# A change to a kernel

A Trainium2 kernel in raw Bass. Each change is traced through the code before it is run; then its result is given, and at the end why.

## The inputs

From the reference program:

~~~python
D_MODEL = 2048
BATCH = 1
SEQ = 256
DEPTH = 2
CHUNK = 64
N_MIXERS = 3
N_RWKV = (DEPTH + 2) // N_MIXERS
N_RET = (DEPTH + 1) // N_MIXERS
N_MLSTM = DEPTH // N_MIXERS
NORM_EPS = 1e-6
RW_HEAD = 64
RW_HEADS = D_MODEL // RW_HEAD
RW_DECAY_LORA = max(32, int(round(1.8 * D_MODEL ** 0.5 / 32)) * 32)
RW_AAA_LORA = max(32, int(round(1.8 * D_MODEL ** 0.5 / 32)) * 32)
RW_MV_LORA = max(32, int(round(1.3 * D_MODEL ** 0.5 / 32)) * 32)
RW_GATE_LORA = max(32, int(round(0.6 * D_MODEL ** 0.8 / 32)) * 32)
RW_GN_EPS = 64e-5
RET_HEADS = 8
RET_DK = D_MODEL // RET_HEADS
RET_DV = 2 * D_MODEL // RET_HEADS
ROPE_BASE = 10000.0
ML_HEADS = 4
ML_DQK = D_MODEL // 2 // ML_HEADS
ML_DV = D_MODEL // ML_HEADS
ML_GATE_CAP = 15.0
D_FF = -(-8 * D_MODEL // (3 * 256)) * 256
kernel_name = 'hybrid_rwkv7_retention_mlstm_trunk'
F32 = jnp.float32
~~~

The reference program's inputs, by name, type and shape:

~~~text
x: float32 [1, 256, 2048]
positions: int32 [1, 256]
norm_mix: float32 [2, 2048]
norm_ffn: float32 [2, 2048]
norm_final: float32 [2048]
rw_mu: float32 [1, 6, 2048]
rw_w_rkv: float32 [1, 3, 2048, 2048]
rw_w0: float32 [1, 2048]
rw_w1: float32 [1, 2048, 96]
rw_w2: float32 [1, 96, 2048]
rw_a0: float32 [1, 2048]
rw_a1: float32 [1, 2048, 96]
rw_a2: float32 [1, 96, 2048]
rw_g1: float32 [1, 2048, 256]
rw_g2: float32 [1, 256, 2048]
rw_k_k: float32 [1, 2048]
rw_k_a: float32 [1, 2048]
rw_r_k: float32 [1, 32, 64]
rw_ln_w: float32 [1, 2048]
rw_ln_b: float32 [1, 2048]
rw_w_o: float32 [1, 2048, 2048]
rw_v0: float32 [1, 2048]
rw_v1: float32 [1, 2048, 64]
rw_v2: float32 [1, 64, 2048]
ret_w_in: float32 [1, 2048, 12288]
ret_gn_w: float32 [1, 4096]
ret_w_out: float32 [1, 4096, 2048]
ml_w_in: float32 [0, 2048, 6152]
ml_b_if: float32 [0, 8]
ml_hn_w: float32 [0, 2048]
ml_w_out: float32 [0, 2048, 2048]
ffn_w1: float32 [2, 2048, 5632]
ffn_w3: float32 [2, 2048, 5632]
ffn_w2: float32 [2, 5632, 2048]
~~~

## The kernel

This version passes the check below. Parts that the changes do not touch are left out, as marked.

~~~python
from contextlib import ExitStack
import numpy as np
import concourse.bass as bass
from concourse import mybir
ALU = mybir.AluOpType
ACT = mybir.ActivationFunctionType
AX_X = mybir.AxisListType.X
F32 = mybir.dt.float32
F32R = mybir.dt.float32r
I32 = mybir.dt.int32
P = 128
T = 256
D = 2048
# ... lines 14 to 16 left out
CHUNK = 64
NC = T // CHUNK
# ... lines 19 to 27 left out
PAIRS = D // P
# ... lines 29 to 40 left out
for _name, _n in (("ident", P), ("ones", P), ("head_ones", P), ("ident2", 64), ("pair_mask", 2), ("strict_mask", 64),
# ... lines 42 to 44 left out
TABLE_WIDTH = _col
def shape_table():
# ... lines 47 to 56 left out
    put("ident2", s[:, None] == tt[None, :])
    pair = half[:, None] == np.arange(2)[None, :]
# ... lines 59 to 69 left out
def trunk_program(nc, x, positions, norm_mix, norm_ffn, norm_final, rw_mu, rw_w_rkv, rw_w0, rw_w1, rw_w2,
                  rw_a0, rw_a1, rw_a2, rw_g1, rw_g2, rw_k_k, rw_k_a, rw_r_k, rw_ln_w, rw_ln_b, rw_w_o,
                  ret_w_in, ret_gn_w, ret_w_out, ffn_w1, ffn_w3, ffn_w2, table, out):
    units = {}
    total = 0
    for name, n in (("decay", 2), ("rate", 2), ("key", 16), ("rec", 16), ("val", 16), ("gate", 4), ("rw_out", DT),
                    ("up0", 8 * UP_BLOCKS), ("down0", FT), ("ret", 12 * RET_HEADS), ("ret_out", 2 * DT),
                    ("up1", 8 * UP_BLOCKS), ("down1", FT)):
        units[name] = total
        total += n
    w1s = [ffn_w1[l].rearrange("(kt p) n -> p kt n", p=P) for l in range(2)]
    w3s = [ffn_w3[l].rearrange("(kt p) n -> p kt n", p=P) for l in range(2)]
    w2s = [ffn_w2[l].rearrange("(kt p) n -> p kt n", p=P) for l in range(2)]
    ret_in = ret_w_in[0].rearrange("(kt p) n -> p kt n", p=P)
    ret_out = ret_w_out[0].rearrange("(kt p) n -> p kt n", p=P)
    x_dram = x[0].rearrange("(tt p) n -> p tt n", p=P)
    out_dram = out[0].rearrange("(tt p) n -> p tt n", p=P)
    base = 16512
    KB = 1024
    def place(name, shape, offset, dtype=F32):
        return nc.alloc_sbuf_tensor_at(name, shape, dtype, offset=base + offset)
    x_res = place("x_res", [P, DT, T], 0)
    raw = place("raw", [P, 2, UNIT], 16 * KB)
    w_hi = place("w_hi", [P, 2, UNIT], 32 * KB, F32R)
    w_lo = place("w_lo", [P, 2, UNIT], 48 * KB, F32R)
    x_hi = place("x_hi", [P, DT, T], 64 * KB, F32R)
    x_lo = place("x_lo", [P, DT, T], 80 * KB, F32R)
    work = place("work", [P, 2, 4, T], 96 * KB)
    small = 104 * KB
    tab_cols = TABLE_COLS["ret_decay"][0]
    tab = place("tab", [P, tab_cols], small)
    small += 4 * tab_cols + 28
    small -= small % 32
    prm = place("prm", [P, PARAM_BLOCKS * P], small)
    small += 4 * PARAM_BLOCKS * P
    rstd = place("rstd", [P, T], small)
    rvar = place("rvar", [P, T], small + KB)
    rvar_at = small + KB
    small += 2 * KB
    zone = small + (-small) % 32
    hid_hi = place("hid_hi", [P, FT, T], zone, F32R)
    hid_lo = place("hid_lo", [P, FT, T], zone + 44 * KB, F32R)
    x_rows = place("x_rows", [P, 2, D], zone)
    param_rows = place("param_rows", [P, PARAM_BLOCKS, P], zone + 16 * KB)
    out_rows = place("out_rows", [P, 2, D], zone)
    ret_hi = place("ret_hi", [P, 2 * DT, T], zone, F32R)
    ret_lo = place("ret_lo", [P, 2 * DT, T], zone + 32 * KB, F32R)
    z = zone + 64 * KB
    ret_decay = place("ret_decay", [P, RET_HEADS, T], z)
    cos = place("cos", [P, T], z + 8 * KB)
    sin = place("sin", [P, T], z + 9 * KB)
    qk_rot = place("qk_rot", [P, 2, 2, T], z + 10 * KB)
    v_rows = place("v_rows", [P, 2, RET_DV], z + 14 * KB)
    probs = place("probs", [P, 3 * P], z + 18 * KB)
    silu_g = place("silu_g", [P, 4, T], z + 20 * KB)
    y_head = place("y_head", [P, 4, T], z + 24 * KB)
    assert base + z + 28 * KB <= nc.sbuf_usable_end and base + zone + 88 * KB <= nc.sbuf_usable_end
    pos_i = place("pos_i", [P, T], z + 14 * KB, I32)
    rot_a, rot_b, rot_c, rot_d = (work[:, k // 2, 2 * (k % 2):2 * (k % 2) + 2] for k in range(4))
    h_in = place("h_in", [P, DT, T + 1], zone)
    out_gate = place("out_gate", [P, DT, T], zone)
    quad_at = zone + 4 * DT * (T + 1)
    quad = place("quad", [P, 4, DT, T], quad_at)
    att_hi = place("att_hi", [P, DT, T], quad_at, F32R)
    att_lo = place("att_lo", [P, DT, T], quad_at + 16 * KB, F32R)
    solve_t = place("solve_t", [P, 1024], quad_at + 32 * KB)
    bonus = place("bonus", [P, DT, T], quad_at + 32 * KB)
    inv_at = quad_at + 64 * KB
    assert base + inv_at + 16 * KB <= nc.sbuf_usable_end
    prep_t = place("prep_t", [P, 4, T], inv_at)
    b_wide = place("b_wide", [P, 2, NC, 2, 64], inv_at + 4 * KB)
    tri_rows = place("tri_rows", [P, 2, NC, 64], inv_at + 8 * KB)
    tri = place("tri", [P, 64, 64], inv_at)
    inv_t = place("inv_t", [P, PAIRS * NC, 64], inv_at)
    lora_hi = place("lora_hi", [P, 1, T], inv_at + 12 * KB, F32R)
    lora_lo = place("lora_lo", [P, 1, T], inv_at + 13 * KB, F32R)
    glora_hi = place("glora_hi", [P, 2, T], 96 * KB, F32R)
    glora_lo = place("glora_lo", [P, 2, T], 98 * KB, F32R)
    chunk_decay = place("chunk_decay", [P, PAIRS, NC], rvar_at)
# ... lines 149 to 163 stand in the diff
    y_scale = place("y_scale", [P, 64, 2], scan_at + 10 * KB)
    def const(name):
        c, n = TABLE_COLS[name]
        return tab[:, c:c + n]
    def param(name, tile):
        r, _ = PARAM_ROWS[name]
        return prm[:, r + tile:r + tile + 1]
    ident, ones = const("ident"), const("ones")
    with ExitStack() as ctx:
        def sem(name):
            return ctx.enter_context(nc.semaphore(name))
        acc = ctx.enter_context(nc.psum_tensor("acc", [P, 8, 512], F32))
        w_loaded = [sem("w_loaded0"), sem("w_loaded1")]
        hi_done = sem("hi_done")
        lo_done = sem("lo_done")
        unit_used = sem("unit_used")
        tables_in = sem("tables_in")
        rows_in = sem("rows_in")
        params_t = sem("params_t")
        params_ready = sem("params_ready")
        x_turned = sem("x_turned")
        x_ready = sem("x_ready")
        norm_sq = sem("norm_sq")
        norm_stat = sem("norm_stat")
        norm_var = sem("norm_var")
        norm_eps_added = sem("norm_eps_added")
        norm_rstd = sem("norm_rstd")
        hn_ready = sem("hn_ready")
        hn_hi = sem("hn_hi")
        hn_lo = sem("hn_lo")
        up_free = sem("up_free")
        silu_done = sem("silu_done")
        hid_hi_done = sem("hid_hi_done")
        hid_lo_done = sem("hid_lo_done")
        out_turned = sem("out_turned")
        out_ready = sem("out_ready")
        out_stored = sem("out_stored")
        pos_in = sem("pos_in")
        decay_in = sem("decay_in")
        rope_step = sem("rope_step")
        rope_sin = sem("rope_sin")
        rope_ready = sem("rope_ready")
        rot_mul = sem("rot_mul")
        rot_done = sem("rot_done")
        v_evac = sem("v_evac")
        silu_g_done = sem("silu_g_done")
        scores_done = sem("scores_done")
        probs_done = sem("probs_done")
        y_done = sem("y_done")
        y_evac = sem("y_evac")
        mean_done = sem("mean_done")
        centred = sem("centred")
        y_sq = sem("y_sq")
        var_done = sem("var_done")
        y_eps_added = sem("y_eps_added")
        y_var = sem("y_var")
        y_rstd = sem("y_rstd")
        y_scaled = sem("y_scaled")
        gated = sem("gated")
        ret_hi_done = sem("ret_hi_done")
        ret_lo_done = sem("ret_lo_done")
        def load_unit(sp, n, src, shape, off=0, parts=P):
            if n >= 2:
                sp.wait_ge(lo_done, n - 1 + off)
            dst = raw[0:parts, n % 2, 0:shape[0] * shape[1]].rearrange("p (k n) -> p k n", k=shape[0])
            sp.dma_start(dst, src).then_inc(w_loaded[n % 2], 16)
        def split_hi(act, n, off=0, parts=P, width=UNIT):
            act.wait_ge(w_loaded[n % 2], 16 * (n // 2 + 1) + 8 * off)
            if n >= 2:
                act.wait_ge(unit_used, n - 1 + off)
            nc.scalar.activation(w_hi[0:parts, n % 2, 0:width], raw[0:parts, n % 2, 0:width],
                                 ACT.Copy).then_inc(hi_done, 1)
        def split_lo(dve, n, off=0, parts=P, width=UNIT):
            dve.wait_ge(hi_done, n + 1 + off)
            nc.vector.tensor_tensor(w_lo[0:parts, n % 2, 0:width], raw[0:parts, n % 2, 0:width],
                                    w_hi[0:parts, n % 2, 0:width].bitcast(F32), ALU.subtract).then_inc(lo_done, 1)
        def unit_product(pe, n, shape, xs, tile_out, first, last, off=0, parts=P):
# ... lines 241 to 255 left out
        def bank_tile(b, f):
            if isinstance(b, int):
# ... lines 258 to 274 left out
        def norm_dve(dve, q):
            dve.wait_ge(norm_stat, 4 * q + 4)
            nc.vector.tensor_scalar(rvar[:], acc[:, 7, 0:T], 1.0 / D, NORM_EPS, ALU.mult,
                                    ALU.add).then_inc(norm_eps_added, 1)
# ... lines 279 to 287 left out
        def fill_act(act, i):
            for j in range(4):
                act.wait_ge(hn_ready, 4 * i + j + 1)
                nc.scalar.activation(x_hi[:, 4 * j:4 * j + 4], work[:, j % 2], ACT.Copy).then_inc(hn_hi, 1)
# ... lines 292 to 304 left out
        def up_sp(sp, l):
            n0 = units[f"up{l}"]
            with sp.Fori(0, UP_BLOCKS) as i:
# ... lines 308 to 310 left out
        def up_act(act, l):
# ... lines 312 to 330 left out
            def hidden_hi(i):
                act.wait_ge(up_free, UP_BLOCKS * l + 2 + i)
                nc.scalar.activation(hid_hi[:, bass.ds(4 * i, 4), :], work[:, 1], ACT.Copy).then_inc(hid_hi_done, 1)
            block(0, False)
            with act.Fori(1, UP_BLOCKS) as i:
# ... lines 336 to 338 left out
        def up_dve(dve, l):
# ... lines 340 to 364 left out
            with dve.Fori(1, UP_BLOCKS) as i:
# ... lines 366 to 368 left out
        def up_pe(pe, l, fill):
            n0 = units[f"up{l}"]
            with pe.Fori(0, UP_BLOCKS) as i:
                pe.wait_ge(up_free, UP_BLOCKS * l + i)
                for u in range(8):
                    pe.wait_ge(hn_lo, 4 * fill + u % 4 + 1)
                    bank = (i % 2) * 4 + 2 * (u // 4)
                    unit_product(pe, n0 + u, (4, 512), x_tiles(4 * (u % 4)), lambda f: bank_tile(bank, f),
                                 u % 4 == 0, u % 4 == 3, off=8 * i)
        def out_sp(sp, stage, w, kt):
            for b in range(2):
                n0 = units[stage] + b * kt // 2
                with sp.Fori(0, kt // 4) as j:
# ... lines 382 to 384 left out
        def out_act(act, stage, kt):
            for b in range(2):
                n0 = units[stage] + b * kt // 2
                with act.Fori(0, kt // 4) as j:
                    for u in range(2):
                        split_hi(act, n0 + u, off=2 * j)
        def out_dve(dve, stage, kt):
            n0 = units[stage]
            def add(b):
                for g in range(2):
# ... lines 395 to 397 left out
                    bank = 4 * (1 - b) + 2 * g
                    nc.vector.tensor_tensor(o, acc[:, bank:bank + 2], o, ALU.add).then_inc(x_ready, 1)
            with dve.Fori(0, kt // 4) as j:
# ... lines 401 to 405 left out
            add(0)
            with dve.Fori(1, kt // 4) as j:
                for u in range(2):
                    split_lo(dve, n1 + u, off=2 * j)
            add(1)
        def out_pe(pe, stage, hi, lo, kt, before_block, before_last):
            for b in range(2):
                n0 = units[stage] + b * kt // 2
                bank = 4 * (1 - b)
                def pair(j, first, last):
                    for u in range(2):
                        def xs(k):
                            if isinstance(j, int):
# ... lines 419 to 421 left out
                        off, n = (0, n0 + 2 * j + u) if isinstance(j, int) else (2 * j, n0 + u)
                        unit_product(pe, n, (2, 1024), xs, lambda f: bank_tile(bank, f), first and u == 0,
# ... lines 424 to 426 left out
                with pe.Fori(1, kt // 4 - 1) as j:
# ... lines 428 to 441 left out
        for _ in range(3):
            e = 2.0 ** (7 - int(np.floor(np.log2(rest))))
            parts_2pi.append(float(np.floor(rest * e) / e))
            rest -= parts_2pi[-1]
        parts_2pi.append(float(np.float32(rest)))
        def rope_dve(dve):
            step = 0
            def then(ins):
                nonlocal step
                step += 1
                ins.then_inc(rope_step, 1)
                dve.wait_ge(rope_step, step)
# ... lines 454 to 457 left out
            then(nc.vector.tensor_scalar(turns, ang, 1.0 / TWO_PI, 1.5 * 2.0 ** 23, ALU.mult, ALU.add))
            then(nc.vector.tensor_scalar(turns, turns, 1.5 * 2.0 ** 23, None, ALU.subtract))
            for c in parts_2pi:
                then(nc.vector.scalar_tensor_tensor(out=ang, in0=turns, scalar=-c, in1=ang, op0=ALU.mult, op1=ALU.add))
# ... lines 462 to 465 left out
            nc.vector.tensor_scalar(cos[:], half, -2.0, 1.0, ALU.mult, ALU.add).then_inc(rope_ready, 1)
        rope_steps = 5 + len(parts_2pi)
        def rope_act(act):
            act.wait_ge(x_ready, 4 * (norm_of["ret"] + 1))
            act.dma_start(pos_i[:], positions.to_broadcast([P, T])).then_inc(pos_in, 16)
# ... lines 471 to 474 left out
            nc.scalar.activation(rot_c[:, 0], rot_b[:, 0], ACT.Sin, scale=0.5).then_inc(rope_sin, 1)
        n_ret = units["ret"]
        def ret_sp(sp):
            with sp.Fori(0, RET_HEADS) as h:
# ... lines 479 to 485 left out
        def ret_pe(pe, fill):
# ... lines 487 to 550 left out
            with pe.Fori(1, RET_HEADS) as h:
# ... lines 552 to 558 left out
        def ret_act(act):
# ... lines 560 to 563 left out
            def take_y(h):
                act.wait_ge(y_done, 1 + h)
                act.wait_ge(gated, h)
                nc.scalar.activation(two_banks(y_head[:]), acc[:, 6:8], ACT.Copy).then_inc(y_evac, 1)
# ... lines 568 to 573 left out
            def take_v(h):
                act.wait_ge(unit_used, n_ret + 8 + 12 * h)
                act.wait_ge(y_done, h)
                nc.scalar.activation(v_rows[:], acc[:, 2:4], ACT.Copy).then_inc(v_evac, 1)
            def high(h):
                act.wait_ge(gated, 1 + h)
                nc.scalar.activation(ret_hi[:, bass.ds(4 * h, 4), :], work[:, 1], ACT.Copy).then_inc(ret_hi_done, 1)
# ... lines 581 to 606 left out
            with act.Fori(1, RET_HEADS) as h:
# ... lines 608 to 614 left out
        def ret_dve(dve):
            def rotate(h, behind):
# ... lines 617 to 622 left out
                c2 = cos[:].rearrange("p (a t) -> p a t", a=1).to_broadcast([P, 2, T])
                s2 = sin[:].rearrange("p (a t) -> p a t", a=1).to_broadcast([P, 2, T])
                nc.vector.tensor_tensor(rot_a, first, c2, ALU.mult)
                nc.vector.tensor_tensor(rot_b, second, s2, ALU.mult)
                nc.vector.tensor_tensor(rot_c, first, s2, ALU.mult)
# ... lines 628 to 630 left out
                nc.vector.tensor_tensor(qk_rot[:, :, 1, :], rot_c, rot_d, ALU.add).then_inc(rot_done, 1)
# ... lines 632 to 637 left out
            def centre(h):
                dve.wait_ge(mean_done, 1 + h)
                mean = acc[:, 6, 0:T]
                for f in range(4):
                    last = nc.vector.scalar_tensor_tensor(out=y_head[:, f], in0=mean, scalar=-1.0 / RET_DV,
                                                          in1=y_head[:, f], op0=ALU.mult, op1=ALU.add)
                last.then_inc(centred, 1)
            def variance(h):
                dve.wait_ge(var_done, 1 + h)
                dve.wait_ge(y_rstd, h)
                nc.vector.tensor_scalar(rvar[:], acc[:, 6, T:2 * T], 1.0 / RET_DV, NORM_EPS, ALU.mult,
                                        ALU.add).then_inc(y_eps_added, 1)
                dve.wait_ge(y_eps_added, 1 + h)
                nc.vector.reciprocal(rvar[:], rvar[:]).then_inc(y_var, 1)
            def gate(h):
                dve.wait_ge(y_rstd, 1 + h)
                r0, _ = PARAM_ROWS["ret_gn_w"]
                for f in range(4):
                    gain = prm[:, r0 + 4 * h + f:r0 + 4 * h + f + 1] if isinstance(h, int) else prm[:, bass.ds(4 * h + (r0 + f), 1)]
# ... lines 657 to 690 left out
            with dve.Fori(1, RET_HEADS) as h:
# ... lines 692 to 698 left out
        DECAY_SCALE = float(np.exp(-0.5))
        GROUPS = PAIRS * NC
# ... lines 701 to 741 left out
        m_mm = sem("m_mm")
        m_done = sem("m_done")
        kbv_done = sem("kbv_done")
        x_mm = sem("x_mm")
        x_done = sem("x_done")
        u_mm = sem("u_mm")
        u_done = sem("u_done")
        y_mm = sem("y_mm")
        y_taken = sem("y_taken")
        s_mm = sem("s_mm")
        dec_done = sem("dec_done")
        s_done = sem("s_done")
# ... lines 754 to 770 left out
        def param4(name, i, k):
            r, _ = PARAM_ROWS[name]
            if isinstance(i, int):
# ... lines 774 to 779 left out
        def rwkv_sp(sp):
            lora_sp(sp, n_dec, rw_w1[0], rw_w2[0])
            lora_sp(sp, n_rate, rw_a1[0], rw_a2[0])
            for name in ("key", "rec", "val"):
                w = rw_w_rkv[0, W_ROW[name]].rearrange("(kt p) n -> p kt n", p=P)
                with sp.Fori(0, 4) as i:
# ... lines 786 to 794 left out
        def mix_group(dve, name):
            i, mu = fill_of[name], MU[name]
            def group(j):
# ... lines 798 to 800 left out
                for k in range(4):
                    last = nc.vector.scalar_tensor_tensor(out=work[:, j % 2, k], in0=work[:, j % 2, k],
                                                          scalar=param("rw_mu", DT * mu + 4 * j + k),
                                                          in1=h_in[:, 4 * j + k, 1:T + 1], op0=ALU.mult, op1=ALU.add)
# ... lines 805 to 820 left out
        def lora_split_act(act, dst, src, which):
            act.wait_ge(lora_act, which + 1)
            nc.scalar.activation(dst, src, ACT.Copy).then_inc(lora_hi_done, 1)
        def lora_act_stage(act, n, which, first_func, bias_name, slot):
# ... lines 825 to 831 left out
            for kt in range(DT):
                ins = nc.scalar.activation(quad[:, slot, kt, :], bank_tile(0, kt), ACT.Sigmoid, bias=param(bias_name, kt))
# ... lines 834 to 838 left out
        def blocks_pe(pe, name, behind_unit=None):
            n0 = units[name]
            with pe.Fori(0, 4) as i:
                pe.wait_ge(block_free, BLOCKS_BEFORE[name] + i)
                for u in range(4):
                    pe.wait_ge(hn_lo, 4 * fill_of[name] + u + 1)
                    bank = (i % 2) * 2
                    unit_product(pe, n0 + u, (4, 512), x_tiles(4 * u), lambda f: bank_tile(bank, f), u == 0, u == 3,
# ... lines 847 to 851 left out
        def prep_act(act, i, part):
# ... lines 853 to 859 left out
            else:
                act.wait_ge(kk_step, 3 * i + 3)
                nc.scalar.activation(work[:, 1], quad[:, SLOT_R, tiles, :], ACT.Exp, scale=DECAY_SCALE).then_inc(decayed, 1)
                act.wait_ge(cum_gap, 1 + i)
                act.wait_ge(decayed, 3 * i + 1)
                nc.scalar.activation(prep_t[:], prep_t[:], ACT.Exp, scale=-DECAY_SCALE).then_inc(decayed, 1)
                nc.scalar.activation(quad[:, SLOT_R, tiles, :], quad[:, SLOT_R, tiles, :], ACT.Exp,
                                     scale=-DECAY_SCALE).then_inc(decayed, 1)
# ... lines 868 to 872 left out
        def prep_dve(dve, i, part):
# ... lines 874 to 889 left out
            else:
# ... lines 891 to 896 left out
                for k in range(4):
                    last = nc.vector.tensor_scalar(prep_t[:, k], flat(quad[:, SLOT_B, bass.ds(4 * i + k, 1), :]), -1.0,
                                                   param4("rw_k_a", i, k), ALU.add, ALU.mult)
                last.then_inc(prep_step, 1)
                dve.wait_ge(prep_step, 5 * i + 3)
                nc.vector.tensor_tensor(b_t, work[:, 0], work[:, 1], ALU.mult)
                nc.vector.scalar_tensor_tensor(out=prep_t[:], in0=prep_t[:], scalar=1.0, in1=k_t, op0=ALU.add,
                                               op1=ALU.mult).then_inc(prep_step, 1)
                dve.wait_ge(decayed, 3 * i + 3)
                dve.wait_ge(prep_step, 5 * i + 4)
                nc.vector.tensor_copy(chunk_decay[:, tiles, :], quad[:, SLOT_R, tiles, CHUNK - 1:T:CHUNK])
                nc.vector.tensor_tensor(k_t, prep_t[:], work[:, 1], ALU.mult).then_inc(prep_step, 1)
                dve.wait_ge(prep_step, 5 * i + 5)
                dve.sem_inc(prep_done, 1)
        def rk_pe(pe, i):
            pe.wait_ge(rk_done, 1 + i)
            for b in range(2):
                mm = nc.tensor.matmul(acc[:, 4 + b, :], const("head_ones"), flat(work[:, 1, 2 * b:2 * b + 2]))
            mm.then_inc(rk_sum, 1)
        def tri_pool(pool):
            pool.wait_ge(tables_in, table_loads)
            mask = const("pair_mask").rearrange("p (a h b) -> p a h b", a=1, b=1).to_broadcast([P, NC, 2, 64])
            for p in range(PAIRS):
                if p == 0:
                    pool.wait_ge(prep_done, 4)
                if p >= 2:
                    pool.wait_ge(tri_mm, p - 1)
                src = quad[:, SLOT_B, p, :].rearrange("p (c a t) -> p c a t", c=NC, a=1).to_broadcast([P, NC, 2, 64])
                nc.gpsimd.tensor_tensor(b_wide[:, p % 2], src, mask, ALU.mult).then_inc(b_wide_done, 1)
                if p >= 1:
                    store(pool, p - 1)
            store(pool, PAIRS - 1)
        def store(pool, p):
            pool.wait_ge(tri_masked, p + 1)
            pool.dma_start(stacked(tri_dram, NC * p, NC), tri_rows[:, p % 2]).then_inc(tri_stored[p % 2], 16)
        def tri_pe(pe):
            for p in range(PAIRS):
                pe.wait_ge(b_wide_done, p + 1)
                if p >= 2:
                    pe.wait_ge(tri_masked, p - 1)
                for c in range(NC):
                    mm = nc.tensor.matmul(acc[:, 4 + p % 2, 64 * c:64 * c + 64], b_wide[:, p % 2, c],
                                          quad[:, SLOT_A, p, 64 * c:64 * c + 64])
                mm.then_inc(tri_mm, 1)
        def tri_dve(dve):
            mask = const("strict_mask").rearrange("p (a t) -> p a t", a=1).to_broadcast([P, NC, 64])
            for p in range(PAIRS):
                dve.wait_ge(tri_mm, p + 1)
                if p >= 2:
                    dve.wait_ge(tri_stored[p % 2], 16 * (p // 2))
                nc.vector.tensor_tensor(tri_rows[:, p % 2],
                                        acc[:, 4 + p % 2, 0:NC * 64].rearrange("p (c t) -> p c t", c=NC), mask,
                                        ALU.mult).then_inc(tri_masked, 1)
        def solve_pool(pool):
            for stored in tri_stored:
                pool.wait_ge(stored, 8 * PAIRS)
            pool.dma_start(flat(tri[:]), tri_dram).then_inc(tri_loaded, 16)
            pool.dma_start(a_dram, flat(quad[:, SLOT_A])).then_inc(tri_loaded, 16)
            pool.wait_ge(tri_loaded, 32)
            step = 0
            for u in range(1, 63):
                w = 63 - u
                t = solve_t[:, 0:u * w].rearrange("p (a b) -> p a b", a=u)
                nc.gpsimd.tensor_tensor(t, tri[:, 0:u, u:u + 1].to_broadcast([P, u, w]),
                                        tri[:, u:u + 1, u + 1:64].to_broadcast([P, u, w]), ALU.mult).then_inc(solve_step, 1)
                pool.wait_ge(solve_step, step + 1)
                nc.gpsimd.tensor_tensor(tri[:, 0:u, u + 1:64], tri[:, 0:u, u + 1:64], t, ALU.add).then_inc(solve_step, 1)
                step += 2
                pool.wait_ge(solve_step, step)
            nc.gpsimd.memset(flat(tri[:])[:, 0:4096:65], 1.0).then_inc(solve_step, 1)
            pool.wait_ge(solve_step, step + 1)
            pool.dma_start(inv_dram, flat(tri[:])).then_inc(inv_stored, 16)
            pool.dma_start(flat(quad[:, SLOT_A]), a_dram).then_inc(inv_loaded, 16)
            pool.wait_ge(inv_stored, 16)
            pool.dma_start(inv_t[:], stacked(inv_dram, 0, GROUPS)).then_inc(inv_loaded, 16)
            pool.wait_ge(inv_loaded, 32)
        def at(g, k):
            if isinstance(g, int):
                return (g + k) % PAIRS, (g + k) // PAIRS * CHUNK
            return (g + (PAIRS + k)) % PAIRS, (g + k) // PAIRS * CHUNK
        def part(ap3, pair, t0, n=CHUNK):
            if isinstance(pair, int):
# ... lines 979 to 989 stand in the diff
            pool.wait_ge(v_loaded, 16)
            pool.wait_ge(gate_out, 2)
            four = const("pair_mask").rearrange("p (a h b) -> p a h b", a=1, b=1).to_broadcast([P, 4, 2, 64])
            one = const("pair_mask").rearrange("p (h b) -> p h b", b=1).to_broadcast([P, 2, 64])
            def step(g, k, least):
# ... lines 995 to 1003 stand in the diff
                else:
                    src = quad[:, :, bass.ds(pair, 1), bass.ds(t0, CHUNK)]
# ... lines 1006 to 1012 stand in the diff
            turns(pool, step)
        def scan_parts(g, k, least):
            out = []
# ... lines 1016 to 1024 stand in the diff
            pe.wait_ge(gate_out, 2)
            ident2 = const("ident2")
            def step(g, k, least):
                (k0, s0, on0), (k1, s1, on1), (k2, s2, on2), (k3, s3, on3) = scan_parts(g, k, least)
                if on0:
                    pair, t0 = at(g, k0)
                    bank = s0 % 2
                    pe.wait_ge(wide_done, g + k0 + 1)
                    if least >= 2:
                        pe.wait_ge(m_done, g + k0 - 1)
                        pe.wait_ge(kbv_done, g + k0 - 1)
                    if isinstance(pair, int):
                        ar = quad[:, SLOT_A:SLOT_R + 1, pair, t0:t0 + CHUNK]
                    else:
                        ar = quad[:, SLOT_A:SLOT_R + 1, bass.ds(pair, 1), bass.ds(t0, CHUNK)].rearrange("p q a t -> p q (a t)")
                    for n in (SLOT_K, SLOT_B):
                        nc.tensor.matmul(acc[:, bank, P * n:P * n + P].rearrange("p (q t) -> p q t", q=2),
# ... lines 1042 to 1048 stand in the diff
                    pe.wait_ge(m_done, g + k1 + 1)
                    pe.wait_ge(kbv_done, g + k1 + 1)
                    if not isinstance(g, int) or g + k1 >= 1:
                        pe.wait_ge(x_done, g + k1)
# ... lines 1053 to 1065 stand in the diff
                    pe.wait_ge(u_done, g + k3 + 1)
                    if not isinstance(g, int) or g + k3 >= 1:
                        pe.wait_ge(y_taken, g + k3)
# ... lines 1069 to 1084 stand in the diff
            return state[:, pair, :] if isinstance(pair, int) else flat(state[:, bass.ds(pair, 1), :])
        def scan_act(act):
            def step(g, k, least):
                (k0, s0, on0), (k1, s1, on1), (k2, s2, on2), (k3, s3, on3) = scan_parts(g, k, least)
                if on0:
# ... lines 1090 to 1105 stand in the diff
                    if isinstance(pair, int):
                        o = y_all[:, pair, t0 // CHUNK, :]
                    else:
                        o = y_all[:, bass.ds(pair, 1), bass.ds((g + k3) // PAIRS, 1), :].rearrange("p a b t -> p (a b t)")
                    nc.scalar.activation(o, acc[:, 6, 0:64], ACT.Copy).then_inc(y_taken, 1)
            act.wait_ge(state_zero, 1)
            turns(act, step)
        def scan_dve(dve):
            masks = const("chunk_mask").rearrange("p (q h t) -> p q h t", q=2, h=2)
            def step(g, k, least):
                (k0, s0, on0), (k1, s1, on1), (k2, s2, on2), (k3, s3, on3) = scan_parts(g, k, least)
                if on0:
                    dve.wait_ge(m_mm, g + k0 + 1)
# ... lines 1119 to 1130 stand in the diff
                    dve.wait_ge(dec_done, g + k3 + 1)
                    if isinstance(pair, int):
                        dec = chunk_decay[:, pair, t0 // CHUNK:t0 // CHUNK + 1]
# ... lines 1134 to 1140 stand in the diff
            dve.wait_ge(bonus_loaded, 16)
            dve.wait_ge(s_mm, GROUPS)
            pm = const("pair_mask")
            step = 0
            def then(ins):
                nonlocal step
                step += 1
                ins.then_inc(ln_step, 1)
                dve.wait_ge(ln_step, step)
            for j in range(4):
                y = y_all[:, 4 * j:4 * j + 4].rearrange("p a c v -> p (a c) v")
                st = slice(16 * j, 16 * j + 16)
                then(nc.vector.tensor_reduce(y_mean[:, st], y, AX_X, ALU.add))
                then(nc.vector.tensor_scalar(y_mean[:, st], y_mean[:, st], 1.0 / RW_HEAD, None, ALU.mult))
                mean = y_mean[:, st].rearrange("p (g a) -> p g a", a=1).to_broadcast([P, 16, 64])
                then(nc.vector.tensor_tensor(y, y, mean, ALU.subtract))
                dve.wait_ge(ln_sq, j + 1)
                sq = work[:, 0].rearrange("p a t -> p (a t)").rearrange("p (g v) -> p g v", v=64)
                then(nc.vector.tensor_reduce(y_inv[:, st], sq, AX_X, ALU.add))
                then(nc.vector.tensor_scalar(y_inv[:, st], y_inv[:, st], 1.0 / RW_HEAD, RW_GN_EPS, ALU.mult, ALU.add))
                then(nc.vector.reciprocal(y_inv[:, st], y_inv[:, st]))
                dve.wait_ge(ln_root, j + 1)
                inv = y_inv[:, st].rearrange("p (g a) -> p g a", a=1).to_broadcast([P, 16, 2])
                then(nc.vector.tensor_tensor(y_scale[:, st], inv,
                                             pm.rearrange("p (a h) -> p a h", a=1).to_broadcast([P, 16, 2]), ALU.mult))
                for q in range(4):
                    p = 4 * j + q
                    if p >= 2:
                        dve.wait_ge(yt_mm, p - 1)
                    src = y_all[:, p].rearrange("p c (a v) -> p c a v", a=1).to_broadcast([P, NC, 2, 64])
                    scale = y_scale[:, NC * p:NC * p + NC].rearrange("p c (h a) -> p c h a", a=1).to_broadcast([P, NC, 2, 64])
                    nc.vector.tensor_tensor(y_wide[:, p % 2], src, scale, ALU.mult).then_inc(y_wide_done, 1)
                if j >= 1:
                    dve.wait_ge(att_lo_done, j)
                dve.wait_ge(yt_mm, 4 * j + 4)
                for q in range(4):
                    p = 4 * j + q
                    last = nc.vector.tensor_scalar(work[:, 1, q], bank_tile(2 * (j % 2), q), param("rw_ln_w", p),
                                                   param("rw_ln_b", p), ALU.mult, ALU.add)
                then(last)
                then(nc.vector.tensor_tensor(work[:, 1], work[:, 1], bonus[:, 4 * j:4 * j + 4], ALU.add))
                nc.vector.tensor_tensor(work[:, 1], work[:, 1], out_gate[:, 4 * j:4 * j + 4],
                                        ALU.mult).then_inc(att_ready, 1)
                dve.wait_ge(att_hi_done, j + 1)
                nc.vector.tensor_tensor(att_lo[:, 4 * j:4 * j + 4], work[:, 1],
                                        att_hi[:, 4 * j:4 * j + 4].bitcast(F32), ALU.subtract).then_inc(att_lo_done, 1)
        LN_STEPS = 9
        def finish_act(act):
            for j in range(4):
                y = y_all[:, 4 * j:4 * j + 4].rearrange("p a c v -> p (a c v)")
                act.wait_ge(ln_step, LN_STEPS * j + 3)
                nc.scalar.activation(flat(work[:, 0]), y, ACT.Square).then_inc(ln_sq, 1)
                act.wait_ge(ln_step, LN_STEPS * j + 6)
                nc.scalar.activation(y_inv[:, 16 * j:16 * j + 16], y_inv[:, 16 * j:16 * j + 16],
                                     ACT.Sqrt).then_inc(ln_root, 1)
                act.wait_ge(att_ready, j + 1)
                nc.scalar.activation(att_hi[:, 4 * j:4 * j + 4], work[:, 1], ACT.Copy).then_inc(att_hi_done, 1)
        def finish_pe(pe):
            for p in range(PAIRS):
                pe.wait_ge(y_wide_done, p + 1)
                if p >= 8 and p % 4 == 0:
                    pe.wait_ge(att_ready, p // 4 - 1)
                for c in range(NC):
                    o = bank_tile(2 * (p // 4 % 2), p % 4)
                    mm = nc.tensor.matmul(o[:, 64 * c:64 * c + 64], y_wide[:, p % 2, c], const("ident2"),
                                          skip_group_check=True)
                mm.then_inc(yt_mm, 1)
        def rwkv_pool(pool):
            tri_pool(pool)
            solve_pool(pool)
            scan_pool(pool)
        def rwkv_pe(pe):
            norm_pe(pe, norm_of["rwkv"])
            lora_pe(pe, "decay", n_dec, 0)
            lora_pe(pe, "rate", n_rate, 1)
            pe.wait_ge(sig_done, 8)
            blocks_pe(pe, "key")
            blocks_pe(pe, "rec", lambda i: prep_pe(pe, i))
            tri_pe(pe)
            pe.wait_ge(tri_masked, PAIRS)
            n0 = units["val"]
            def val_block(i, behind):
                pe.wait_ge(block_free, BLOCKS_BEFORE["val"] + i)
                for u in range(4):
                    pe.wait_ge(hn_lo, 4 * fill_of["val"] + u + 1)
                    bank = (i % 2) * 2
                    unit_product(pe, n0 + u, (4, 512), x_tiles(4 * u), lambda f: bank_tile(bank, f), u == 0, u == 3,
# ... lines 1228 to 1231 left out
            with pe.Fori(1, 4) as i:
# ... lines 1233 to 1252 left out
        def rwkv_act(act):
# ... lines 1254 to 1258 left out
            lora_act_stage(act, n_rate, 1, ACT.Copy, "rw_a0", SLOT_B)
            mixed_act(act, "key", n_rate + 1)
            def take_block(name, i, dst, done):
                act.wait_ge(unit_used, units[name] + 4 + 4 * i)
                nc.scalar.activation(two_banks(dst), block_banks(i), ACT.Copy).then_inc(done, 1)
# ... lines 1264 to 1271 left out
            with act.Fori(1, 4) as i:
# ... lines 1273 to 1275 left out
            with act.Fori(0, 4) as i:
# ... lines 1277 to 1284 left out
            def take_values(i):
                act.wait_ge(unit_used, units["val"] + 4 + 4 * i)
                act.wait_ge(bonus_stored, 16 * i)
                nc.scalar.activation(two_banks(work[:, 0]), block_banks(i), ACT.Copy).then_inc(val_out, 1)
# ... lines 1289 to 1305 left out
            with act.Fori(1, 4) as i:
# ... lines 1307 to 1318 left out
            nc.scalar.activation(out_gate[:, 0:8].rearrange("p a t -> p (a t)").rearrange("p (b s) -> p b s", b=4),
                                 acc[:, 0:4], ACT.Copy).then_inc(gate_out, 1)
            scan_act(act)
            act.wait_ge(s_mm, GROUPS)
# ... lines 1323 to 1325 left out
        def rwkv_dve(dve):
# ... lines 1327 to 1344 left out
            for kt in range(DT):
                if kt % 4 == 0:
                    dve.wait_ge(sig_done, kt // 4 + 1)
                last = nc.vector.tensor_tensor_scan(quad[:, SLOT_R, kt], const("scan_mask"), quad[:, SLOT_A, kt], 0.0,
                                                    ALU.mult, ALU.add)
# ... lines 1350 to 1353 left out
            with dve.Fori(0, 4) as i:
# ... lines 1355 to 1376 left out
            with dve.Fori(1, 4) as i:
# ... lines 1378 to 1407 left out
            with dve.Fori(1, 4) as i:
# ... lines 1409 to 1420 left out
            nc.vector.memset(state[:], 0.0).then_inc(state_zero, 1)
# ... lines 1422 to 1435 left out
        for name, src in (("norm_mix", norm_mix), ("norm_ffn", norm_ffn), ("norm_final", norm_final),
# ... lines 1437 to 1443 left out
            while done < n:
                first, blk = (r + done) % P, (r + done) // P
                k = min(n - done, P - first)
                param_pieces.append((param_rows[first:first + k, blk, :], rows[done:done + k, :]))
# ... lines 1448 to 1473 left out
        def _(act):
# ... lines 1475 to 1485 left out
            for j in range(4):
                act.wait_ge(out_turned, j + 1)
                nc.scalar.activation(out_rows[:, :, 512 * j:512 * j + 512], acc[:, 2 * (j % 2):2 * (j % 2) + 2],
                                     ACT.Copy).then_inc(out_ready, 1)
# ... lines 1490 to 1562 left out
def kernel(**inputs):
# ... lines 1564 to 1567 left out
    for name in _INS:
        a = np.ascontiguousarray(inputs[name])
        arrays[f"in_{name}"] = a
        args.append(nc.dram_tensor(f"in_{name}", a.shape, mybir.dt.from_np(a.dtype), kind="ExternalInput").ap())
    arrays["shape_table"] = shape_table()
    args.append(nc.dram_tensor("shape_table", (P, TABLE_WIDTH), F32, kind="ExternalInput").ap())
    args.append(nc.dram_tensor("out_0", (1, T, D), F32, kind="ExternalOutput").ap())
# ... lines 1575 to 1577 left out
~~~

## The check

Each version is built for the chip and then run in the instruction-level simulator with its race detector on. The run must end, and the outputs must be finite and agree with the reference within bounds. A version can fail by a data race, a semaphore race, a deadlock, NaN or inf, wrong values, a read of memory that it has not written, or a refusal by the build. The simulator fills memory that was never written with NaN and refuses most reads of bytes that still belong to an earlier tile.

## Change 1, to the kernel above

~~~diff
--- before.py
+++ after.py
@@ -149,15 +149,15 @@
     v_feat = place("v_feat", [P, DT, T], 64 * KB)
     y_all = place("y_all", [P, PAIRS, NC, 64], 80 * KB)
     scan_at = 32 * KB
-    quad_wide = place("quad_wide", [P, 4, 4, 2, 64], scan_at)
-    v_wide = place("v_wide", [P, 4, 2, 64], scan_at + 8 * KB)
-    inv_wide = place("inv_wide", [P, 4, 2, 64], scan_at + 10 * KB)
-    mix_wide = place("mix_wide", [P, 4, 3, 2, 64], scan_at + 12 * KB)
-    kbv_rows = place("kbv_rows", [P, 4, 2 * P + 64], scan_at + 18 * KB)
-    x_stack = place("x_stack", [P, 4, 64], scan_at + 23 * KB)
-    u_stack = place("u_stack", [P, 4, 64], scan_at + 24 * KB)
-    state = place("state", [P, PAIRS, 64], scan_at + 25 * KB)
-    state_dec = place("state_dec", [P, 4, 64], scan_at + 29 * KB)
+    quad_wide = place("quad_wide", [P, 8, 4, 2, 64], scan_at)
+    v_wide = place("v_wide", [P, 4, 2, 64], scan_at + 16 * KB)
+    inv_wide = place("inv_wide", [P, 8, 2, 64], scan_at + 18 * KB)
+    kbv_rows = place("kbv_rows", [P, 4, 2 * P + 64], scan_at + 22 * KB)
+    state = place("state", [P, PAIRS, 64], scan_at + 27 * KB)
+    mix_wide = place("mix_wide", [P, 4, 3, 2, 64], 96 * KB)
+    x_stack = place("x_stack", [P, 2, 64], 102 * KB)
+    u_stack = place("u_stack", [P, 2, 64], 102 * KB + 512)
+    state_dec = place("state_dec", [P, 4, 64], 103 * KB)
     y_wide = place("y_wide", [P, 2, NC, 2, 64], scan_at)
     y_mean = place("y_mean", [P, 64], scan_at + 8 * KB)
     y_inv = place("y_inv", [P, 64], scan_at + 9 * KB)
@@ -979,11 +979,11 @@
                 return ap3[:, pair, t0:t0 + n]
             return flat(ap3[:, bass.ds(pair, 1), bass.ds(t0, n)])
         def turns(eng, step):
-            for g in range(4):
+            for g in range(8):
                 step(g, 0, g)
-            with eng.Fori(1, GROUPS // 4) as it:
-                for k in range(4):
-                    step(4 * it, k, 4)
+            with eng.Fori(1, GROUPS // 8) as it:
+                for k in range(8):
+                    step(8 * it, k, 8)
             for k in range(3):
                 step(GROUPS, k, GROUPS + k)
         def scan_pool(pool):
@@ -995,9 +995,11 @@
                 if isinstance(g, int) and g + k >= GROUPS:
                     return
                 pair, t0 = at(g, k)
-                slot = k if not isinstance(g, int) else (g + k) % 4
+                slot = k if not isinstance(g, int) else (g + k) % 8
                 if least >= 4:
-                    pool.wait_ge(s_mm, g + (k - 3))
+                    pool.wait_ge(m_mm, g + (k - 3))
+                if least >= 8:
+                    pool.wait_ge(s_mm, g + (k - 7))
                 if isinstance(pair, int):
                     src = quad[:, :, pair, t0:t0 + CHUNK].rearrange("p q (a t) -> p q a t", a=1)
                     v_src, i_src = v_feat[:, pair, t0:t0 + CHUNK], inv_t[:, pair * NC + t0 // CHUNK, :]
@@ -1006,7 +1008,7 @@
                     v_src = part(v_feat, pair, t0)
                     i_src = flat(inv_t[:, bass.ds(pair * NC + (g + k) // PAIRS, 1), :])
                 nc.gpsimd.tensor_tensor(quad_wide[:, slot], src.to_broadcast([P, 4, 2, 64]), four, ALU.mult)
-                nc.gpsimd.tensor_tensor(v_wide[:, slot], v_src.rearrange("p (a t) -> p a t", a=1).to_broadcast([P, 2, 64]),
+                nc.gpsimd.tensor_tensor(v_wide[:, slot % 4], v_src.rearrange("p (a t) -> p a t", a=1).to_broadcast([P, 2, 64]),
                                         one, ALU.mult)
                 nc.gpsimd.tensor_tensor(inv_wide[:, slot], i_src.rearrange("p (a t) -> p a t", a=1).to_broadcast([P, 2, 64]),
                                         one, ALU.mult).then_inc(wide_done, 1)
@@ -1016,9 +1018,9 @@
             for lag in range(4):
                 if isinstance(g, int):
                     here = 0 <= g + k - lag < GROUPS
-                    out.append((k - lag, (g + k - lag) % 4, here))
+                    out.append((k - lag, (g + k - lag) % 8, here))
                 else:
-                    out.append((k - lag, (k - lag) % 4, True))
+                    out.append((k - lag, (k - lag) % 8, True))
             return out
         def scan_pe(pe):
             pe.wait_ge(state_zero, 1)
@@ -1042,7 +1044,7 @@
                                          quad_wide[:, s0, n], ar, skip_group_check=True)
                     for n in (SLOT_K, SLOT_B):
                         nc.tensor.transpose(acc[:, 2 + bank, P * n:P * n + P], flat(quad_wide[:, s0, n]), ident)
-                    nc.tensor.matmul(acc[:, 2 + bank, 2 * P:2 * P + 64], v_wide[:, s0], ident2,
+                    nc.tensor.matmul(acc[:, 2 + bank, 2 * P:2 * P + 64], v_wide[:, s0 % 4], ident2,
                                      skip_group_check=True).then_inc(m_mm, 1)
                 if on1:
                     pair, t0 = at(g, k1)
@@ -1053,13 +1055,13 @@
                     o = acc[:, 4, 0:64]
                     nc.tensor.matmul(o, quad_wide[:, s1, SLOT_A], part_state(pair), start=True, stop=False,
                                      skip_group_check=True)
-                    nc.tensor.matmul(o, mix_wide[:, s1, 0], kbv_rows[:, s1, 2 * P:2 * P + 64], start=False, stop=True,
+                    nc.tensor.matmul(o, mix_wide[:, s1 % 4, 0], kbv_rows[:, s1 % 4, 2 * P:2 * P + 64], start=False, stop=True,
                                      skip_group_check=True).then_inc(x_mm, 1)
                 if on2:
                     pe.wait_ge(x_done, g + k2 + 1)
                     if not isinstance(g, int) or g + k2 >= 1:
                         pe.wait_ge(u_done, g + k2)
-                    nc.tensor.matmul(acc[:, 5, 0:64], inv_wide[:, s2], x_stack[:, s2],
+                    nc.tensor.matmul(acc[:, 5, 0:64], inv_wide[:, s2], x_stack[:, s2 % 2],
                                      skip_group_check=True).then_inc(u_mm, 1)
                 if on3:
                     pair, t0 = at(g, k3)
@@ -1069,16 +1071,16 @@
                     o = acc[:, 6, 0:64]
                     nc.tensor.matmul(o, quad_wide[:, s3, SLOT_R], part_state(pair), start=True, stop=False,
                                      skip_group_check=True)
-                    nc.tensor.matmul(o, mix_wide[:, s3, 1], kbv_rows[:, s3, 2 * P:2 * P + 64], start=False, stop=False,
+                    nc.tensor.matmul(o, mix_wide[:, s3 % 4, 1], kbv_rows[:, s3 % 4, 2 * P:2 * P + 64], start=False, stop=False,
                                      skip_group_check=True)
-                    nc.tensor.matmul(o, mix_wide[:, s3, 2], u_stack[:, s3], start=False, stop=True,
+                    nc.tensor.matmul(o, mix_wide[:, s3 % 4, 2], u_stack[:, s3 % 2], start=False, stop=True,
                                      skip_group_check=True).then_inc(y_mm, 1)
                     if not isinstance(g, int) or g + k3 >= 1:
                         pe.wait_ge(s_done, g + k3)
                     o = acc[:, 7, 0:64]
-                    nc.tensor.matmul(o, kbv_rows[:, s3, 0:P], kbv_rows[:, s3, 2 * P:2 * P + 64], start=True, stop=False,
+                    nc.tensor.matmul(o, kbv_rows[:, s3 % 4, 0:P], kbv_rows[:, s3 % 4, 2 * P:2 * P + 64], start=True, stop=False,
                                      skip_group_check=True)
-                    nc.tensor.matmul(o, kbv_rows[:, s3, P:2 * P], u_stack[:, s3], start=False, stop=True,
+                    nc.tensor.matmul(o, kbv_rows[:, s3 % 4, P:2 * P], u_stack[:, s3 % 2], start=False, stop=True,
                                      skip_group_check=True).then_inc(s_mm, 1)
             turns(pe, step)
         def part_state(pair):
@@ -1090,16 +1092,16 @@
                     act.wait_ge(m_mm, g + k0 + 1)
                     if least >= 4:
                         act.wait_ge(s_mm, g + k0 - 3)
-                    nc.scalar.activation(kbv_rows[:, s0], acc[:, 2 + s0 % 2, 0:2 * P + 64], ACT.Copy).then_inc(kbv_done, 1)
+                    nc.scalar.activation(kbv_rows[:, s0 % 4], acc[:, 2 + s0 % 2, 0:2 * P + 64], ACT.Copy).then_inc(kbv_done, 1)
                 if on2:
                     pair, t0 = at(g, k2)
                     act.wait_ge(u_mm, g + k2 + 1)
-                    nc.scalar.activation(u_stack[:, s2], acc[:, 5, 0:64], ACT.Copy).then_inc(u_done, 1)
+                    nc.scalar.activation(u_stack[:, s2 % 2], acc[:, 5, 0:64], ACT.Copy).then_inc(u_done, 1)
                     if isinstance(pair, int):
                         dec = chunk_decay[:, pair, t0 // CHUNK:t0 // CHUNK + 1]
                     else:
                         dec = flat(chunk_decay[:, bass.ds(pair, 1), bass.ds((g + k2) // PAIRS, 1)])
-                    nc.scalar.activation(state_dec[:, s2], part_state(pair), ACT.Copy, scale=dec).then_inc(dec_done, 1)
+                    nc.scalar.activation(state_dec[:, s2 % 4], part_state(pair), ACT.Copy, scale=dec).then_inc(dec_done, 1)
                 if on3:
                     pair, t0 = at(g, k3)
                     act.wait_ge(y_mm, g + k3 + 1)
@@ -1119,12 +1121,12 @@
                     if least >= 4:
                         dve.wait_ge(s_mm, g + k0 - 3)
                     m1 = acc[:, s0 % 2, 0:P].rearrange("p (q a t) -> p q a t", q=2, a=1).to_broadcast([P, 2, 2, 64])
-                    nc.vector.tensor_tensor(mix_wide[:, s0, 0:2], m1, masks, ALU.mult)
+                    nc.vector.tensor_tensor(mix_wide[:, s0 % 4, 0:2], m1, masks, ALU.mult)
                     m2 = acc[:, s0 % 2, P + 64:T].rearrange("p (a t) -> p a t", a=1).to_broadcast([P, 2, 64])
-                    nc.vector.tensor_tensor(mix_wide[:, s0, 2], m2, masks[:, 1], ALU.mult).then_inc(m_done, 1)
+                    nc.vector.tensor_tensor(mix_wide[:, s0 % 4, 2], m2, masks[:, 1], ALU.mult).then_inc(m_done, 1)
                 if on1:
                     dve.wait_ge(x_mm, g + k1 + 1)
-                    nc.vector.tensor_copy(x_stack[:, s1], acc[:, 4, 0:64]).then_inc(x_done, 1)
+                    nc.vector.tensor_copy(x_stack[:, s1 % 2], acc[:, 4, 0:64]).then_inc(x_done, 1)
                 if on3:
                     pair, t0 = at(g, k3)
                     dve.wait_ge(s_mm, g + k3 + 1)
@@ -1134,7 +1136,7 @@
                     else:
                         dec = flat(chunk_decay[:, bass.ds(pair, 1), bass.ds((g + k3) // PAIRS, 1)])
                     nc.vector.scalar_tensor_tensor(out=part_state(pair), in0=acc[:, 7, 0:64], scalar=dec,
-                                                   in1=state_dec[:, s3], op0=ALU.mult, op1=ALU.add).then_inc(s_done, 1)
+                                                   in1=state_dec[:, s3 % 4], op0=ALU.mult, op1=ALU.add).then_inc(s_done, 1)
             turns(dve, step)
         def finish_dve(dve):
             dve.wait_ge(y_taken, GROUPS)
~~~

### Trace

1. The diff by hunk.
- Placement: `quad_wide` and `inv_wide` grow to 8 slots. `x_stack` and `u_stack` shrink to 2. `mix_wide`, `x_stack`, `u_stack` and `state_dec` move to 96 KB and up; `v_wide`, `inv_wide`, `kbv_rows` and `state` shift.
- `turns`: 8 head steps, then `Fori(1, 8)` with 8 steps each, tail of 3 unchanged.
- `scan_pool`: slot modulo 8; waits on `m_mm` (least >= 4) and `s_mm` (least >= 8); `v_wide` uses `slot % 4`.
- `scan_parts`: slots modulo 8.
- `scan_pe`, `scan_act`, `scan_dve`: `% 4` for `v_wide`, `mix_wide`, `kbv_rows`, `state_dec`; `% 2` for the stacks. PSUM banks keep `s0 % 2`, 4, 5, 6, 7.

2. Placement in bytes per partition.
- `quad_wide` is 8*4*2*64*4 = 16384, 32 to 48 KB. `v_wide` is 2 KB, 48 to 50. `inv_wide` is 4 KB, 50 to 54. `kbv_rows` is 4*320*4 = 5120, 54 to 59. `state` is 4 KB, 59 to 63.
- `mix_wide` is 4*3*128*4 = 6144, 96 to 102. `x_stack` is 512 bytes, 102 to 102.5. `u_stack` reaches 103. `state_dec` is 1 KB, 103 to 104.
- No two scan buffers overlap. The top, 104 KB, is where `tab` starts, so nothing spills into the tables. The first group lies inside `w_hi` and `w_lo` (32 to 64). The second exactly covers `work` (96 to 104), whose low half also holds `glora_hi` and `glora_lo` (96 to 100).

3. Index arithmetic. Head: `step(g, 0, g)` for g = 0..7. Loop: `it` = 1..7 gives groups 8 to 63. Tail: `step(64, k, 64 + k)` drains lags 1 to 3, and Pool returns there.
- At `it` = 1, k = 0: g = 8, lag 1 is group 7, slot (0-1) % 8 = 7, as Pool wrote it in the head. Its `% 4` is 3 and `% 2` is 1.
- At `it` = 4, k = 2: group 34, slot 2, and 34 % 8 = 2. Lag 3 is group 31, slot (2-3) % 8 = 7, and 31 % 8 = 7.
- Tail k = 2: lag 3 is group 63, slot 65-3+1 = 63 % 8 = 7.
Since g is a multiple of 8, reductions to 4 and 2 and the bank parity all agree. `at` with g = 16, k = -1 gives pair 31 % 16 = 15, chunk 0, which is group 15. The numbering is consistent.

4. Can Pool overwrite a slot still being read? For group n, `v_wide[n % 4]` was last read for group n-4, by the matmul that itself carries `.then_inc(m_mm, 1)`. The wait `m_mm >= n-3` is that matmul's count. At n = 4 it is 1.
`quad_wide` and `inv_wide` slot n % 8 was last used by group n-8: stage 0 (A to K slots), stage 1 (`SLOT_A`), stage 2 (`inv_wide`), stage 3 (`SLOT_R`), all before that group's `s_mm`. The wait is `s_mm >= n-7`; at n = 8 it is 1. The Trainium skill (TensorE) states that matmuls start and complete in program order, so the last increment covers the earlier reads. Groups 4..7 need no `s_mm` wait, as their slots are first used. Closed.

5. PE consuming Pool data: `pe.wait_ge(wide_done, g + k0 + 1)`, with the increment on the third Pool product. The GPSIMD queue is strict FIFO per core, and an instruction completes only when all eight cores have finished; each core reaches the third product after its first two. Stage 2 of the same group reads `inv_wide` under that same wait. Closed.

6. Four-slot buffers. DVE writes `mix_wide[n % 4]` after `s_mm >= n-3`, group n-4's last matmul; ACT writes `kbv_rows[n % 4]` after the same count. Both are guarded by `least >= 4`, true from group 4. `state_dec[n % 4]` is overwritten by ACT after `u_mm >= n+1`: PE issued it at step n+2, and at step n+1 PE had waited `s_done >= n-2`, so DVE's update for n-4 was over. Closed.

7. Do two slots suffice for `x_stack`? DVE writes group n after `x_mm >= n+1`, from PE step n+1. The reader of the same slot is group n-2's u product, PE step n. In-order PE completion puts that read before the x product of n. Example: n = 9 writes slot 1 after `x_mm` 10; group 7's u product ran at step 9, the x product at step 10. Closed by `dve.wait_ge(x_mm, g + k1 + 1)`.
`u_stack`: ACT writes n after `u_mm >= n+1`, step n+2. Group n-2's y and state products ran at step n+1. Example: n = 9 at step 11, group 7's readers at step 10. Closed by `act.wait_ge(u_mm, g + k2 + 1)`.

8. Could the new Pool wait deadlock? Pool for n needs stage 0 of n-4 (step n-4) and stage 3 of n-8 (step n-5). PE reaches step n-4 needing only `wide_done` up to n-3, which Pool has already given. ACT and DVE at that step wait for earlier PE work. No cycle.

9. The move into `work`: what still touches 96 to 104 KB when the scan begins? First scan writes are DVE's `mix_wide` after `m_mm >= 1` and `x_stack` after `x_mm >= 1`, ACT's `u_stack` and `state_dec` after `u_mm >= 1`. Those follow PE's `pe.wait_ge(gate_out, 2)`.
- `gate_out` is raised by ACT's copy of the gate product, the printed one just before `scan_act(act)`, and by DVE's, so the PE reads of `glora_hi` and `glora_lo` are over.
- Gate mixing fills `work[:, j % 2]` and its splits read it, but PE needs `hn_lo` for the gate input, so those reads precede.
- The value stage copies into `work[:, 0]`, and a DMA reads from that area. `bonus_stored` paces it; the final wait is in left-out lines. Yet the gate mix refills both halves of `work`, as `mix_group` prints, so the earlier program already had to finish that before the gate.
Whether left-out lines use `work` between gate and scan end cannot be read; the printed `rwkv_act` and `rwkv_pool` go straight into the scan.

10. `state` moves from 57..61 to 59..63 KB. Both lie in `w_lo` slot 1 (56 to 64 KB). Its memset's wait is left out. The gate's weights, 16 * 256 and 2 * 2048 values per partition in 4 units, average 2048 per unit, the whole 8 KB of a slot. A wait adequate for the old bytes is adequate for the new ones if the units are full. Pool's new `inv_wide` and `quad_wide` writes wait on `gate_out` 2, after all gate reads of `w_hi` and `w_lo`.

11. The other end. `y_wide`, `y_mean`, `y_inv`, `y_scale` now fall on `quad_wide`; `finish_dve` waits `s_mm, GROUPS`, after PE's last read and therefore all Pool writes. ACT's Square into `work[:, 0]` waits on `ln_step` 3, behind the same wait. DVE writes `work[:, 1]` over `u_stack` and `state_dec`: PE has read the first, and DVE's own update read the second many waited steps earlier. `dec_done` orders ACT's last write. Closed.

12. Legality and initialisation: every product fills both halves through masks, so no unwritten byte is read. Operand shapes and engines are unchanged; Pool touches SBUF only. `m_mm` still has a single producer.

13. Forecast: the slot counts, waits and aliases hold. The riskiest access is the scan's use of `work`, closed by `pe.wait_ge(gate_out, 2)`; next is the two-slot `u_stack`, closed by the `u_mm` wait. The residual risk is a left-out user of `work` or a narrow wait before the memset of `state`. The version should pass.

Verdict before the run: it passes the check (chance of passing: 88 in 100).

### Result

The version passed the check.

## Why change 1 passed

A near version failed with a data race:

~~~text
RaceCondition: Single-core race (core 0)
WRITE(state_dec_103) without proper synchronization with prior op READ(state_dec_103) which is DVE instruction #371, but this WRITE is only synchronized with DVE instructions through #370.
[cut]
~~~

From that version to this one:

~~~diff
--- before.py
+++ after.py
@@ -158,5 +158,5 @@
     x_stack = place("x_stack", [P, 2, 64], 102 * KB)
     u_stack = place("u_stack", [P, 2, 64], 102 * KB + 512)
-    state_dec = place("state_dec", [P, 2, 64], 103 * KB)
+    state_dec = place("state_dec", [P, 4, 64], 103 * KB)
     y_wide = place("y_wide", [P, 2, NC, 2, 64], scan_at)
     y_mean = place("y_mean", [P, 64], scan_at + 8 * KB)
@@ -1102,5 +1102,5 @@
                     else:
                         dec = flat(chunk_decay[:, bass.ds(pair, 1), bass.ds((g + k2) // PAIRS, 1)])
-                    nc.scalar.activation(state_dec[:, s2 % 2], part_state(pair), ACT.Copy, scale=dec).then_inc(dec_done, 1)
+                    nc.scalar.activation(state_dec[:, s2 % 4], part_state(pair), ACT.Copy, scale=dec).then_inc(dec_done, 1)
                 if on3:
                     pair, t0 = at(g, k3)
@@ -1137,5 +1137,5 @@
                         dec = flat(chunk_decay[:, bass.ds(pair, 1), bass.ds((g + k3) // PAIRS, 1)])
                     nc.vector.scalar_tensor_tensor(out=part_state(pair), in0=acc[:, 7, 0:64], scalar=dec,
-                                                   in1=state_dec[:, s3 % 2], op0=ALU.mult, op1=ALU.add).then_inc(s_done, 1)
+                                                   in1=state_dec[:, s3 % 4], op0=ALU.mult, op1=ALU.add).then_inc(s_done, 1)
             turns(dve, step)
         def finish_dve(dve):
~~~

The tight place is the ring of `state_dec`. For group n, ACT waits `act.wait_ge(u_mm, g + k2 + 1)` before writing. That wait reaches DVE only through PE. PE issues group n's u product after `x_done` n+1, and its previous step had waited `pe.wait_ge(s_done, g + k3)`, that is n-2. This proves DVE's state updates through group n-3.

In DVE's step the `x_stack` copy of group n comes just before the state update of group n-2. `x_done` n+1 therefore stops one instruction short of that update.

With `state_dec[:, s2 % 2]`, ACT overwrites the operand of the n-2 update, which nothing orders. The message fits: the prior read is DVE #371, and the write is synchronized only through #370. The state update is the only printed DVE instruction that reads `state_dec`, so #371 is such an update; that it is the n-2 one and that #370 is that copy is read from the code, as the message names instructions by id only.

With `s2 % 4` and four slots the overwritten operand belongs to group n-4, inside the proven range. The rule comes from the code: a ring needs at least as many slots as the lag that the waits prove, here three. `x_stack` and `u_stack` can have two slots because their readers are PE products that precede the one whose count the writer waits for.

On a chip. No chip run of this version is shown, and a pass in the simulator leaves that open.

The trace in hindsight. The forecast was right. Step 6 decided it: "at step n+1 PE had waited `s_done >= n-2`, so DVE's update for n-4 was over" recounts correctly, and the same count gives n-3 as the newest update proven, so n-2 is not. Step 13 named the use of `work` and `u_stack` as riskiest and left out `state_dec`, where the near version broke.

Step 4 is false in "stage 0 (A to K slots)": from `quad_wide`, stage 0 reads `SLOT_K` and `SLOT_B`. The `s_mm` wait covers them anyway.

Steps 9 and 10 rested partly on left-out lines, the other users of `work` and the memset's wait. The pass settles those doubts for the checker.

To carry over. When a change cuts or moves the ring buffers of a software pipeline, find for each ring the newest reader that the writer's wait proves finished, through other engines if need be, and compare that lag with the slot count; the order of instructions inside the reader's step can cost one slot.
